# A change to a kernel

A Trainium2 kernel in Tile. Each change is traced through the code before it is run; then its result is given, and at the end why.

## The reference

~~~python
import numpy as np
def setup_inputs():
    B, N = 8, 2176
    return {
        "a": np.random.randn(B, N, N).astype(np.float32),
        "b": np.random.randn(B, N, N).astype(np.float32),
    }
def reference(a, b):
    prod = np.matmul(a, b)
    traces = np.diagonal(prod, axis1=1, axis2=2).sum(axis=-1)
    return traces.astype(np.float32)
import numpy as _np_drawn
_drawn = setup_inputs
def setup_inputs():
    _np_drawn.random.seed(228853995)
    return _drawn()
~~~

## The kernel

This version passes the check below.

~~~python
from contextlib import ExitStack
import concourse.bass as bass
import concourse.tile as tile
from concourse import mybir
from concourse._compat import with_exitstack
class Counted:
    def __init__(self, nc, name):
        self.sem, self.count = nc.alloc_semaphore(name), 0
    def by(self, ins, n=1):
        ins.then_inc(self.sem, n)
        self.count += n
        return self.count
@with_exitstack
def kernel_body(
    ctx: ExitStack,
    tc: tile.TileContext,
    a: bass.AP,
    b: bass.AP,
    out: bass.AP,
):
    nc = tc.nc
    P = 128
    BATCH, N, N2 = a.shape
    assert N == N2 and N % P == 0
    NT = N // P
    SIX, FIVE = 6, 5
    TWICE = 2 * SIX
    assert TWICE + FIVE == NT
    LAST = BATCH - 1
    UNEVEN, NARROW, COUNTS = 3, 416, (39, 84, 5)
    assert sum(COUNTS) == P and UNEVEN < LAST
    bf16 = mybir.dt.bfloat16
    f32 = mybir.dt.float32
    MUL, ADD = mybir.AluOpType.mult, mybir.AluOpType.add
    SLOTS = 3
    HALF = 8 * P
    const = ctx.enter_context(tc.tile_pool(name="const", bufs=1))
    big = ctx.enter_context(tc.tile_pool(name="big", bufs=1))
    psum = ctx.enter_context(tc.tile_pool(name="psum", bufs=1, space=bass.MemoryType.PSUM))
    at = big.tile([P, NT, N], bf16, tag="at")
    a_six = big.tile([P, TWICE, N], bf16, tag="a_six")
    b_six = big.tile([P, TWICE, N], bf16, tag="b_six")
    five = big.tile([P, FIVE, N], bf16, tag="five")
    identity32 = const.tile([P, P], f32, tag="identity32")
    identity16 = const.tile([P, P], bf16, tag="identity16")
    ones = const.tile([P, 1], f32, tag="ones")
    sums = const.tile([P, 2 * LAST], f32, tag="sums")
    late = const.tile([P, 8], f32, tag="late")
    diagonal = const.tile([P, P], bf16, tag="diagonal")
    result = const.tile([P, BATCH], f32, tag="result")
    slots = [psum.tile([P, 8, P], f32, tag=f"aT{k}", name=f"aT{k}") for k in range(SLOTS)]
    trace_ps = psum.tile([P, P], f32, tag="trace")
    total = psum.tile([1, 2 * LAST + 8], f32, tag="total")
    groups = [(0, SIX), (SIX * P, SIX), (TWICE * P, FIVE)]
    def tiles_of(rows, start, m):
        words = rows.bitcast(f32)
        dst = at[:, :, start:start + P * m].rearrange("q v (p r) -> q v p r", r=m)
        pairs, singles = [], []
        for first, bm in groups:
            v = first // P
            if bm % 2 == 0:
                for t in range(bm // 2):
                    pairs.append((v + 2 * t, first // 2 + t, bm // 2))
            else:
                singles += [(v + r, first + r, bm) for r in range(bm)]
        for v, c0, step in pairs:
            yield (
                [(f32, r, words[:, r, c0:c0 + step * (P - 1) + 1:step]) for r in range(m)],
                dst[:, v:v + 2, :, :],
                lambda ps: ps[:, 0:m, :].bitcast(bf16).rearrange("q r (p s) -> q s p r", s=2),
            )
        each = 16 // m
        for at0 in range(0, len(singles), each):
            some = singles[at0:at0 + each]
            yield (
                [
                    (bf16, n * m + r, rows[:, r, c0:c0 + step * (P - 1) + 1:step])
                    for n, (_, c0, step) in enumerate(some) for r in range(m)
                ],
                dst[:, some[0][0]:some[0][0] + len(some), :, :],
                lambda ps, k=len(some): ps.bitcast(bf16).rearrange("q a b -> q (a b)")[
                    :, 0:k * m * P
                ].rearrange("q (n r p) -> q n p r", r=m, p=P),
            )
    six_tiles = [
        t for g in range(2)
        for t in tiles_of(a_six[:, g * SIX:(g + 1) * SIX, :], g * SIX * P, SIX)
    ]
    five_tiles = list(tiles_of(five, TWICE * P, FIVE))
    tiles = five_tiles + six_tiles
    EACH, HEAD = len(tiles), len(five_tiles)
    SECOND = HEAD + len(six_tiles) // 2
    on_vector = [n for n in range(EACH) if n % 4 == 3]
    on_scalar = [n for n in range(EACH) if n % 4 != 3]
    def flat(t):
        return t.rearrange("p r k -> p (r k)")
    def six(src):
        return src[0:TWICE * P, :].rearrange("(g p r) k -> p g (r k)", g=2, r=SIX)
    def rows_of(src, start, m, r0, r1):
        return src[start:start + P * m, :].rearrange("(p r) k -> p (r k)", r=m)[:, r0 * N:r1 * N]
    by_twos = "p (g r) k -> p g (r k)"
    def last_b(v):
        if v < TWICE:
            return b_six[:, v, :]
        return five[:, v - TWICE, :]
    class Piece:
        def __init__(self, v0, v1, lo=0, hi=N, parts=((0, P),)):
            self.v0, self.v1, self.lo, self.hi, self.parts = v0, v1, lo, hi, parts
            t, base = (b_six, 0) if v0 < TWICE else (five, TWICE)
            start, m = next((s, m) for s, m in groups if s <= v0 * P < s + m * P)
            r0, r1 = v0 - start // P, v1 - start // P
            assert r1 <= m and (v1 - v0 == 1 or (lo, hi) == (0, N))
            self.dst = flat(t[:, v0 - base:v1 - base, :])[:, lo:hi + (v1 - v0 - 1) * N]
            src = b[LAST, start:start + P * m, :].rearrange("(p r) k -> p (r k)", r=m)
            self.src = src[:, r0 * N + lo:(r1 - 1) * N + hi]
    pieces = [
        Piece(0, 3), Piece(3, 6), Piece(6, 9), Piece(9, 12), Piece(12, 14),
        Piece(14, 15), Piece(15, 16),
        Piece(16, 17, 4 * P, N), Piece(16, 17, P, 4 * P), Piece(16, 17, 0, P),
    ]
    shares = [
        (0, N, 0), (0, N, 0), (0, N, 0), (0, N, 0), (0, 0, 6), (0, N, 0), (HALF, N, 2),
        (4 * P, 8 * P, 0), (0, 0, 0), (0, 0, 0),
    ]
    words, middle = flat(b_six[:, 0:2, :].bitcast(f32)), N // 2
    nc.scalar.dma_start(out=words, in_=rows_of(a[0], TWICE * P, FIVE, 0, 1))
    nc.scalar.copy(out=five[:, 0, :middle], in_=words[:, :middle])
    nc.vector.tensor_copy(out=five[:, 0, middle:], in_=words[:, middle:])
    with tc.tile_critical(no_gpsimd_drain=True) as section:
        def counted(name):
            return Counted(nc, name)
        d_a6, d_a5, d_b6, d_b5 = (counted(f"load_{x}") for x in ("a6", "a5", "b6", "b5"))
        d_half = [counted(f"half{g}") for g in range(2)]
        d_late = [counted(f"late{n}") for n in range(len(pieces))]
        zeros, ready = counted("zeros"), counted("ready")
        moved, made = nc.alloc_semaphore("moved"), nc.alloc_semaphore("made")
        free = [nc.alloc_semaphore(f"free{k}") for k in range(SLOTS)]
        scalar_done, vector_done = counted("scalar_done"), counted("vector_done")
        product, early, added = counted("product"), counted("early"), counted("added")
        parts, summed, resulted = counted("parts"), counted("summed"), counted("resulted")
        stored, idle = counted("stored"), nc.alloc_semaphore("idle")
        gp = nc.gpsimd
        arrivals, b6_full = [], []
        def fetch(count, dst, src, opens=0):
            reached = count.by(gp.dma_start(out=dst, in_=src), 16)
            if opens:
                arrivals.append((count.sem, reached, opens))
        for n in range(BATCH):
            if n == 0:
                fetch(d_a5, flat(five[:, 1:FIVE, :]), rows_of(a[0], TWICE * P, FIVE, 1, FIVE), 1)
            else:
                gp.wait_ge(product.sem, 2 * n - 1)
                fetch(d_a5, flat(five), rows_of(a[n], TWICE * P, FIVE, 0, FIVE), 1)
                gp.wait_ge(made, EACH * n)
            if n < LAST:
                fetch(d_a6, a_six.rearrange(by_twos, g=2), six(a[n]), 2)
            else:
                for g in range(2):
                    fetch(
                        d_half[g], flat(a_six[:, g * SIX:(g + 1) * SIX, :]),
                        rows_of(a[n], g * SIX * P, SIX, 0, SIX), 1,
                    )
            if n == 0:
                tc.wait_critical_data_deps()
                gp.wait_ge(zeros.sem, 2)
                for t in (identity32, identity16):
                    ready.by(gp.affine_select(
                        out=t, in_=t, compare_op=mybir.AluOpType.not_equal, fill=1.0, base=0,
                        pattern=[[-1, P]], channel_multiplier=1,
                    ))
            if n < LAST:
                gp.wait_ge(made, EACH * n + HEAD)
                fetch(d_b5, flat(five), rows_of(b[n], TWICE * P, FIVE, 0, FIVE))
                if n:
                    gp.wait_ge(product.sem, 2 * n)
                dst, src = b_six.rearrange(by_twos, g=2), six(b[n])
                if n == UNEVEN:
                    cut, p0 = SIX * N - NARROW, 0
                    fetch(d_b6, dst[:, :, :cut], src[:, :, :cut])
                    for count in COUNTS:
                        p1 = p0 + count
                        fetch(d_b6, dst[p0:p1, :, cut:], src[p0:p1, :, cut:])
                        p0 = p1
                else:
                    fetch(d_b6, dst, src)
                b6_full.append(d_b6.count)
                continue
            gp.wait_ge(product.sem, 2 * n)
            for k, piece in enumerate(pieces):
                if piece.v0 == TWICE:
                    gp.wait_ge(made, EACH * n + HEAD)
                for p0, p1 in piece.parts:
                    fetch(d_late[k], piece.dst[p0:p1], piece.src[p0:p1])
        for _ in range(20):
            gp.sem_inc(idle)
        gp.drain()
        sp = nc.sync
        for sem, reached, opens in arrivals:
            sp.wait_ge(sem, reached)
            sp.sem_inc(moved, opens)
        pe = nc.tensor
        pe.wait_ge(ready.sem, 3)
        for k in range(SLOTS):
            pe.sem_inc(free[k])
        with pe.Fori(0, BATCH):
            for n, (moves, _, _) in enumerate(tiles):
                if n in (0, HEAD, SECOND):
                    pe.wait_ge(moved, 1).then_inc(moved, -1)
                ps = slots[n % SLOTS]
                pe.wait_ge(free[n % SLOTS], 1).then_inc(free[n % SLOTS], -1)
                for dtype, place, src in moves:
                    if dtype == f32:
                        last = pe.transpose(ps[:, place, :], src, identity32)
                    else:
                        ps16 = ps.bitcast(bf16).rearrange("q a b -> q (a b)")
                        last = pe.transpose(ps16[:, place * P:(place + 1) * P], src, identity16)
                last.then_inc(made, 1)
        pe.wait_ge(product.sem, 2 * LAST)
        early.by(pe.matmul(total[:, 0:2 * LAST], ones, sums, start=True, stop=True))
        pe.wait_ge(scalar_done.sem, BATCH)
        pe.wait_ge(vector_done.sem, BATCH)
        work = []
        for k, (piece, (lo, hi, more)) in enumerate(zip(pieces, shares)):
            mine = []
            for v in range(piece.v0, piece.v1):
                row = last_b(v)
                for c in range(piece.lo, piece.hi, P):
                    if not lo <= c < hi:
                        mine.append((k, at[:, v, c:c + P], row[:, c:c + P]))
            work += mine
            if more:
                x = at[:, piece.v1 - 1, :]
                work += [(k, x[:, 0:P], x[:, 0:4 * P])] * more
        waited, real = -1, [w for w in work if w[2].shape[-1] == P]
        for w in work:
            k, x, y = w
            if k != waited:
                pe.wait_ge(d_late[k].sem, d_late[k].count)
                waited = k
            if y.shape[-1] == P:
                ins = pe.matmul(trace_ps, x, y, start=w is real[0], stop=w is real[-1])
            else:
                pe.matmul(slots[0][:, 0:4, :], x, y, start=True, stop=True)
        added.by(ins)
        act = nc.scalar
        for n in range(BATCH):
            for t in on_scalar:
                _, dst, view = tiles[t]
                if t == on_scalar[0] and n:
                    act.wait_ge(product.sem, 2 * n)
                act.wait_ge(made, EACH * n + t + 1)
                ins = act.copy(out=dst, in_=view(slots[t % SLOTS]))
                if t != on_scalar[-1]:
                    ins.then_inc(free[t % SLOTS], 1)
                else:
                    scalar_done.by(ins)
        dve = nc.vector
        ready.by(dve.memset(ones, 1.0))
        for t in (identity32, identity16):
            zeros.by(dve.memset(t, 0.0))
        def multiply_reduce(x, y, acc, out=None):
            return dve.tensor_tensor_reduce(
                out=x if out is None else out, in0=x, in1=y, scale=1.0, scalar=0.0,
                op0=MUL, op1=ADD, accum_out=acc,
            )
        for n in range(BATCH):
            for t in on_vector:
                _, dst, view = tiles[t]
                if t == on_vector[0] and n:
                    dve.wait_ge(product.sem, 2 * n)
                dve.wait_ge(made, EACH * n + t + 1)
                ins = dve.tensor_copy(out=dst, in_=view(slots[t % SLOTS]))
                if t != on_vector[-1]:
                    ins.then_inc(free[t % SLOTS], 1)
                else:
                    vector_done.by(ins)
            dve.wait_ge(vector_done.sem, n + 1).then_inc(free[on_vector[-1] % SLOTS], 1)
            dve.wait_ge(scalar_done.sem, n + 1).then_inc(free[on_scalar[-1] % SLOTS], 1)
            if n == LAST:
                continue
            for k, (load, full, t, v0) in enumerate((
                (d_b5, 16 * (n + 1), five, TWICE), (d_b6, b6_full[n], b_six, 0),
            )):
                dve.wait_ge(load.sem, full)
                product.by(multiply_reduce(
                    flat(at[:, v0:v0 + t.shape[1], :]), flat(t), sums[:, 2 * n + k:2 * n + k + 1],
                ))
        dve.wait_ge(early.sem, 1)
        dve.reduce_sum(
            out=result[:1, 0:LAST],
            in_=total[:, 0:2 * LAST].rearrange("o (b n) -> o b n", n=2),
            axis=mybir.AxisListType.X,
        )
        cols = 0
        for k, (piece, (lo, hi, _)) in enumerate(zip(pieces, shares)):
            if hi > lo:
                dve.wait_ge(d_late[k].sem, d_late[k].count)
                t, base = (b_six, 0) if piece.v0 < TWICE else (five, TWICE)
                if piece.v1 - piece.v0 > 1:
                    x = flat(at[:, piece.v0:piece.v1, :])
                    y = flat(t[:, piece.v0 - base:piece.v1 - base, :])
                else:
                    x, y = at[:, piece.v0, lo:hi], last_b(piece.v0)[:, lo:hi]
                parts.by(multiply_reduce(x, y, late[:, cols:cols + 1]))
                cols += 1
        dve.wait_ge(added.sem, 1)
        parts.by(multiply_reduce(identity32, trace_ps, late[:, cols:cols + 1], out=diagonal))
        cols += 1
        pe.wait_ge(parts.sem, cols)
        summed.by(pe.matmul(
            total[:, 2 * LAST:2 * LAST + cols], ones, late[:, :cols], start=True, stop=True,
        ))
        dve.wait_ge(summed.sem, 1)
        resulted.by(dve.reduce_sum(
            out=result[:1, LAST:], in_=total[:, 2 * LAST:2 * LAST + cols],
            axis=mybir.AxisListType.X,
        ))
        sp.wait_ge(resulted.sem, 1)
        stored.by(sp.dma_start(
            out=out.rearrange("(a b) -> a b", a=1), in_=result[:1, :],
        ), 16)
    landed = gp.to_reg(16)
    awaited = gp.wait_ge(stored.sem, landed).then_inc(stored.sem, 1)
    tc.add_manual_dep(
        awaited.ins, section.name,
        mybir.DependencyInfo(mybir.DependencyClass.NoSync, mybir.DependencyReason.DATA),
    )
_INS = ['a', 'b']
_OUTS = [((8,), 'float32')]
def kernel(**inputs):
    import numpy as _np
    import concourse.bacc as _bacc
    import concourse.tile as _tile
    from concourse import mybir as _mybir
    from concourse.bass_utils import run_bass_kernel_spmd as _run
    nc = _bacc.Bacc("TRN2", target_bir_lowering=False, num_devices=1)
    arrays, args = {}, []
    for name in _INS:
        a = _np.ascontiguousarray(inputs[name])
        if a.dtype.kind in "iu":
            a = a.astype(_np.int64)
        arrays[f"in_{name}_dram"] = a
        args.append(nc.dram_tensor(f"in_{name}_dram", a.shape, _mybir.dt.from_np(a.dtype), kind="ExternalInput").ap())
    for i, (shape, dtype) in enumerate(_OUTS):
        dt = _mybir.dt.from_np(_np.dtype(dtype))
        args.append(nc.dram_tensor(f"out_{i}_dram", shape, dt, kind="ExternalOutput").ap())
    with _tile.TileContext(nc) as tc:
        kernel_body(tc, *args)
    r = _run(nc, [arrays], core_ids=[0])
    got = tuple(r.results[0][f"out_{i}_dram"] for i in range(len(_OUTS)))
    return got[0]
~~~

## The check

Each version is built for the chip and then run in the instruction-level simulator with its race detector on. The run must end, and the outputs must be finite and agree with the reference within bounds. A version can fail by a data race, a semaphore race, a deadlock, NaN or inf, wrong values, a read of memory that it has not written, or a refusal by the build. The simulator fills memory that was never written with NaN and refuses most reads of bytes that still belong to an earlier tile. Tile gives a tile its slot at its first write; tiles of one tag take their slots in the order in which the code first writes them, while other ready work may be reordered; a deadlock over slots is found when the kernel is built.

## Change 1, to the kernel above

~~~diff
--- before.py
+++ after.py
@@ -45,12 +45,12 @@
     identity16 = const.tile([P, P], bf16, tag="identity16")
     ones = const.tile([P, 1], f32, tag="ones")
     sums = const.tile([P, 2 * LAST], f32, tag="sums")
-    late = const.tile([P, 8], f32, tag="late")
+    late = const.tile([P, 9], f32, tag="late")
     diagonal = const.tile([P, P], bf16, tag="diagonal")
     result = const.tile([P, BATCH], f32, tag="result")
     slots = [psum.tile([P, 8, P], f32, tag=f"aT{k}", name=f"aT{k}") for k in range(SLOTS)]
     trace_ps = psum.tile([P, P], f32, tag="trace")
-    total = psum.tile([1, 2 * LAST + 8], f32, tag="total")
+    total = psum.tile([1, 2 * LAST + 9], f32, tag="total")
     groups = [(0, SIX), (SIX * P, SIX), (TWICE * P, FIVE)]
     def tiles_of(rows, start, m):
         words = rows.bitcast(f32)
@@ -119,7 +119,7 @@
         Piece(16, 17, 4 * P, N), Piece(16, 17, P, 4 * P), Piece(16, 17, 0, P),
     ]
     shares = [
-        (0, N, 0), (0, N, 0), (0, N, 0), (0, N, 0), (0, 0, 6), (0, N, 0), (HALF, N, 2),
+        (0, N, 0), (0, N, 0), (0, N, 0), (0, N, 0), (0, N, 0), (0, N, 6), (HALF, N, 2),
         (4 * P, 8 * P, 0), (0, 0, 0), (0, 0, 0),
     ]
     words, middle = flat(b_six[:, 0:2, :].bitcast(f32)), N // 2
~~~

### Trace

1. The diff, hunk by hunk.
- `late` grows from [P, 8] to [P, 9], f32, SBUF pool `const`.
- `total` grows from 2 * LAST + 8 = 22 to 23 f32 columns on one PSUM partition.
- `shares[4]` (piece 4, rows 12 and 13 of `at`, `five[:, 0:2]`) goes from (0, 0, 6) to (0, N, 0).
- `shares[5]` (piece 5, row 14) goes from (0, N, 0) to (0, N, 6). Semaphores touched through `shares`: `d_late[4]`, `d_late[5]`, `parts`.

2. Do the widths match the new column count? The vector loop runs a piece when `hi > lo`: pieces 0 to 7, eight of them, so `cols` reaches 8. The trace reduction takes `late[:, 8:9]` and `cols` becomes 9. `late` has 9 columns, all written. `pe.wait_ge(parts.sem, cols)` waits for 9, and nine `parts.by` calls raise it to 9. The final matmul writes `total[:, 14:23]`, exactly the new end. This closes.

3. Space. `late` goes from 32 to 36 bytes per partition, a small growth. In PSUM each slot is 8 * 128 * 4 = 4096 bytes, two banks. Three slots take six, `trace_ps` one and `total` (92 bytes) one: eight banks, as many as the Trainium skill's PSUM page gives a partition. No new bank is needed.

4. Coverage of the products. Piece 4 has lo = 0, hi = N, so `if not lo <= c < hi` drops all of its 34 PE tiles, and the vector engine reduces `flat(at[:, 12:14, :])` with `flat(five[:, 0:2, :])`, 4352 elements each. Piece 5 was and is wholly on the vector engine. Piece 6: PE takes c = 0 to 7P (8 tiles), vector takes HALF to N. Piece 7 starts at 4P: vector has 4P to 8P, PE has 8P to N (9 tiles). Pieces 8 and 9 give PE 3 and 1. Every element is counted once.

5. Accumulation flags. `real` now begins at the first tile of piece 6, which gets `start=True`; the last is piece 9's tile with `stop=True`. The filler matmuls go to `slots[0][:, 0:4, :]`, not to the bank of `trace_ps`, so they do not clear its bits. The last entry of `work` is real, so `added.by(ins)` is attached to a real matmul. The first entry of `work` is now a filler with k = 5, so PE waits on `d_late[5]` first and skips `d_late[4]`; it no longer reads piece 4's data. This closes.

6. Slot reuse by the fillers. PE waits `scalar_done` and `vector_done` for BATCH before `work`. Each engine's last copy of the last trip carries those increments; its earlier copies out of the slots precede that one in a strict FIFO queue. Nothing reads the fillers' output.

7. What do the moved fillers read? `x = at[:, piece.v1 - 1, :]` with piece 5 gives row 14, and each of the six takes `x[:, 0:P]` as stationary and `x[:, 0:4 * P]` as moving. So PE reads `at[:, 14, 0:512]`, 1024 bytes per partition. Does anyone write those bytes then?

8. The vector engine handles piece 5 by `x, y = at[:, piece.v0, lo:hi], last_b(piece.v0)[:, lo:hi]`, that is `at[:, 14, 0:2176]`. It calls `multiply_reduce(x, y, late[:, cols:cols + 1])` without `out`, and `out=x if out is None else out` makes the elementwise output go back to `x`. All of `at[:, 14, :]` is overwritten, columns 0 to 511 included.

9. What orders the two? PE's waits before the fillers, the `moved` and `free` waits inside its loop aside: `product` at 14, `ready`, both done counters and `d_late[5]` at 16. The vector engine's wait before the write: the same `d_late[5]` at 16, after its own pieces 0 to 4. PE does not wait on `parts` until after all of `work`. The vector engine next waits on PE at `added`, after piece 7. So neither direction has an edge: the read of row 14 and the write of row 14 both follow one load and are otherwise free. The Trainium skill's architecture overview says engines run in parallel and are ordered only through semaphores.

10. Were the old filler rows disjoint? Piece 4's fillers read row 13, and with lo = hi = 0 no vector write touched it. Piece 6's fillers read `at[:, 15, 0:512]`, while the vector engine writes `at[:, 15, 1024:2176]`: disjoint. Only the new pairing at piece 5 overlaps.

11. Weighing. The filler results are discarded, so the numbers would agree and no wait can hang. The unordered SBUF read by PE against the in-place vector write of `at[:, 14, 0:512]` exists on every schedule, and the race detector is on. The forecast is a data race on row 14 of `at`.

Verdict before the run: it fails with a data race (chance of passing: 4 in 100).

### Result

The version failed with a data race.

~~~text
RaceCondition: Single-core race (core 0)
WRITE(at_64) without proper synchronization with prior op READ(at_64) which is PE instruction #1503, but this WRITE is only synchronized with PE instructions through #1497.
Prior Instruction I-458 :  PE Matmult out=[dt.float32@aT0_75_set:[[1024, 128], [1, 512]]] in=[dt.bfloat16@at_64_set+30464:[[36992, 128], [1, 512]], dt.bfloat16@at_64_set+30464:[[36992, 128], [1, 128]]] start_tensor_calc=True stop_tensor_calc=True tile_size=(128, 128) tile_position=(0, 0) 
Current Instruction I-976 : DVE TENSOR_TENSOR_REDUCE wait:S[late5]>=16 out=[dt.bfloat16@at_64_set+30464:[[36992, 128], [1, 2176]], dt.float32@late_72_set+5:[[9, 128], [1, 1]]] in=[dt.bfloat16@at_64_set+30464:[[36992, 128], [1, 2176]], dt.bfloat16@five_67_set+4352:[[10880, 128], [1, 2176]], 0, 1] isa_opcode=174 verify=True op_name=TENSOR_TENSOR_REDUCE rd1_en=True subdim=0 shape=CustomDveShape.TTSS imm2=0.0 row=1 perf_max=0 stateful=False 
~~~

## Trying a fix

Steps 7 to 9 found it: `at_64_set+30464` is row 14 (14 * 2176); the prior I-458, PE #1503, is a filler, and I-976 is piece 5's in-place `TENSOR_TENSOR_REDUCE` after `late5` reaches 16. Fillers need a source row whose first 512 columns stay unwritten.

~~~diff
--- before.py
+++ after.py
@@ -230,5 +230,5 @@
             work += mine
             if more:
-                x = at[:, piece.v1 - 1, :]
+                x = at[:, NT - 1, :]
                 work += [(k, x[:, 0:P], x[:, 0:4 * P])] * more
         waited, real = -1, [w for w in work if w[2].shape[-1] == P]
~~~

All eight fillers now read row 16, columns 0 to 511, complete once both done counters reach BATCH. The vector engine writes only columns 512 to 1023 of that row, so the ranges meet but do not overlap. The filler results are still discarded, and no wait, column count or bank changes. The remaining risk is a second fault behind the first, such as in piece 4's new reduction, but the ninth column was recounted and closes. Chance of passing: 94 in 100.

The patched version passed the check.

The run confirms that the race on row 14 is gone and that no second fault hid behind it; the patched version was not run on a chip. The patch cures the fault: it moves the fillers' read off the written bytes, adds no wait and gives up no part of the change. Piece 6's two fillers moved from row 15 as well, which the fault did not require.

## Why change 1 failed

The rule, from the message, is that a write needs synchronization with another engine's prior read of the same bytes, even when, as here, the read's result is discarded. Before the change, the six fillers read row 13, which no vector instruction wrote in the late phase.

By the code, only the checker objects: the fillers' product goes to `slots[0]`, which nothing reads afterwards, and their read changes no operand. Not run on a chip.

The trace in hindsight. The forecast was right. Steps 7 to 9 decided it, and step 10 rightly separates the old row 13 and the row 15 fillers. The patched version keeps the eight vector shares, the nine `parts` increments, `total[:, 14:23]` and the 8, 9, 3 and 1 PE tiles, and its pass agrees with that recount. The results do not test step 11's remark that the numbers would agree in the failing version; the unread filler output supports it.

To carry over. When a dummy PE matmul is moved to another piece, check that no other engine writes the bytes it reads, for instance as the in-place output of a vector reduction, unless a semaphore orders the read and the write, even though the dummy's result is discarded. In SBUF, other columns of a row that is being written are safe to read.
